# A change to a kernel

A Trainium2 kernel in raw Bass. Each change is traced through the code before it is run; then its result is given, and at the end why.

## The inputs

From the reference program:

~~~python
D_MODEL = 2048
BATCH = 1
SEQ = 512
DEPTH = 1
MIX_W = D_MODEL
ATT_W = MIX_W // 2
HEAD_DIM = 128
N_ATT_HEADS = ATT_W // HEAD_DIM
CONV_W = MIX_W // 4
CONV_TAPS = 3
POOL_W = MIX_W - ATT_W - CONV_W
POOL_WINDOWS = (2, 4, 8, 16)
POOL_GROUP = POOL_W // len(POOL_WINDOWS)
Q_BLOCK = 128
LN_EPS = 1e-5
DEEPNORM_ALPHA = (2 * DEPTH) ** 0.25
DEEPNORM_BETA = (8 * DEPTH) ** -0.25
IN_WIDTHS = (ATT_W, ATT_W, ATT_W, ATT_W, N_ATT_HEADS,
             CONV_W, CONV_W, CONV_W, CONV_W, POOL_W, POOL_W)
IN_W = sum(IN_WIDTHS)
IN_SPLITS = tuple(sum(IN_WIDTHS[:i + 1]) for i in range(len(IN_WIDTHS) - 1))
CHUNK = 64
D_MIX = D_MODEL
ATTN_WIDTH = D_MIX // 2
SSD_WIDTH = D_MIX - ATTN_WIDTH
ATTN_HEAD_DIM = 128
ATTN_Q_HEADS = ATTN_WIDTH // ATTN_HEAD_DIM
ATTN_KV_HEADS = 2
ROPE_THETA = 500000.0
ROPE_PARTIAL_DIV = 4
IDX_HEADS = 16
IDX_HEAD_DIM = 64
IDX_TOPK_MAX = 256
SSD_HEAD_DIM = 64
SSD_HEADS = SSD_WIDTH // SSD_HEAD_DIM
SSD_GROUPS = 4
SSD_STATE = 128
SSD_CONV = 4
def setup_inputs(seed=0):
    out = dict(first_inputs(seed))
    for name, value in second_inputs(seed + 1).items():
        if name != "x":
            out[name + "_2"] = value
    return out
def setup_inputs(seed=0):
    import zlib
    import numpy as np
    out = dict(_drawn_inputs(seed))
    spreads = {}
    factors = {'pool_scale': 4.027, 'conv_b_2': 8.0, 'd_skip_2': 2.692, 'ln_b_2': 5.569}
    for name, (base, spread) in spreads.items():
        noise = np.random.default_rng([zlib.crc32(name.encode()), seed]).standard_normal(out[name].shape)
        drawn = base * np.exp(spread * noise) if base else spread * noise
        out[name] = __import__('jax').numpy.asarray(drawn.astype(out[name].dtype))
    for name, factor in factors.items():
        out[name] = (out[name] * factor).astype(out[name].dtype)
    return out
~~~

## The kernel

This version passes the check below. Parts that the changes do not touch are left out, as marked.

~~~python
from contextlib import ExitStack, contextmanager
import concourse.bass as bass
from concourse import mybir
import numpy as np
P = 128
S = 512
D = 2048
QB = S // P
KT = D // P
UNIT = 1024
UK = UNIT // P
HEADS = 8
SSD_HEADS = 16
# ... lines 14 to 17 left out
ALPHA = 2.0 ** 0.25
# ... lines 19 to 28 left out
T_IDX = T_SSD + 6 * GROUPS
T_KV = T_IDX + 8
T_HEAD2 = T_KV + 4
T_BACK2 = T_HEAD2 + 2 * HEADS
# ... lines 33 to 40 stand in the diff
SEVEN = ["S3", "A22", "S2", "A11", "S1", "A12", "S4"]
HALVES = [(of, pair) for of in SEVEN for pair in range(2)]
UNITS = 4 * len(HALVES)
SPLIT = range(1, 40, 2)
STREAMED = {"A11": 0, "A12": 8, "S4": 16}
MADE_UNITS = {"A22": 0, "S2": 8, "S3": 16, "S1": 24}
MADE = 32
BLOCKS_OF = {"S3": ["C21", "C22"], "A22": ["C21"], "S2": ["C21", "C22", "C12"], "A11": ["C21", "C22", "C11", "C12"],
             "S1": ["C22", "C12"], "A12": ["C11"], "S4": ["C12"]}
FIRST_OF = {"C21": "S3", "C22": "S3", "C12": "S2", "C11": "A11"}
# ... lines 51 to 63 stand in the diff
NPAR = 0
for _name, _n in (("b_f", 1), ("conv_w", 12), ("pool_scale", 4), ("conv_w2", 64), ("conv_b2", 16),
                  ("dt_bias", 1), ("a_log", 1), ("d_skip", 8), ("norm_w", 8), ("inv_count", 16), ("ln1_g", KT), ("ln1_b", KT)):
    PC[_name] = NPAR
# ... lines 68 to 70 left out
        self.eng, self.sem, self.n, self.off = eng, sem, 0, 0
# ... lines 72 to 84 left out
def at(i, n=1):
# ... lines 86 to 89 left out
SECOND_SLOTS = list(range(UK, KT)) + list(range(UK))
EARLY = [8, 6]
def block_kernel(nc, x_t, x_rows, w_fg, stream, params, pool_w, ln1, ln2, rope_idx, rope_qk, out):
    fp32, fp32r = mybir.dt.float32, mybir.dt.float32r
    ACT, ALU, AX = mybir.ActivationFunctionType, mybir.AluOpType, mybir.AxisListType.X
    MULT, ADD, SUB, MIN, MAX = ALU.mult, ALU.add, ALU.subtract, ALU.min, ALU.max
# ... lines 96 to 100 left out
    with ExitStack() as ctx:
        def sb(name, shape, dt=fp32):
            return ctx.enter_context(nc.sbuf_tensor(name, shape, dt))
        def sem(name):
            return ctx.enter_context(nc.semaphore(name))
        planes_hi = sb("planes_hi", [P, KT, S], fp32r)
        planes_lo = sb("planes_lo", [P, KT, S], fp32r)
        feats_at = nc.sbuf_base
        feats = sb("feats", [P, KT, S])
# ... lines 110 to 127 left out
        bias = sb("bias", [P, QB, S])
        probs = sb("probs", [P, QB, S])
# ... lines 130 to 151 left out
        rowsum = sb("rowsum", [P, QB])
        rinv = sb("rinv", [P, QB])
# ... lines 154 to 159 left out
        sum_hi = [nc.alloc_sbuf_tensor_at(f"sum_hi{i}", [P, UK, S // 2], fp32r, offset=a) for i, a in enumerate((kT_at, wide_at))]
        sum_lo = [nc.alloc_sbuf_tensor_at(f"sum_lo{i}", [P, UK, S // 2], fp32r, offset=a) for i, a in enumerate((qT_at, probsT_at))]
# ... lines 162 to 167 left out
        def sum_of(name, lo=False):
# ... lines 169 to 200 left out
        def sum_src(part):
            name, k0, k1 = part[:2], int(part[3]), int(part[5])
# ... lines 203 to 207 left out
        def row(r):
            return feats[:, 4 * r:4 * r + 4, :].rearrange("p a b -> p (a b)")
        def half_row(r, i):
            return row(r)[:, HALF * i:HALF * i + HALF]
        def norm_part(r, i):
            return row(r)[:, NORM_CUTS[r][i]:NORM_CUTS[r][i + 1]]
# ... lines 214 to 227 left out
        HALF_SETS = [B[0:2], B[2:4], [ACC[1], ACC[0]], [O, M]]
        SET_OF = [0, 1, 2, 3, 0, 1, 2, 3, 0, 1, 2, 3, 2, 3]
        TURNED = [B, B, B, [O, M, B[0], B[1]]]
# ... lines 231 to 237 left out
        hi_ready, lo_ready, unit_used = sem("hi_ready"), sem("lo_ready"), sem("unit_used")
# ... lines 239 to 246 left out
        plane_hi, planes_ready = sem("plane_hi"), sem("planes_ready")
# ... lines 248 to 252 left out
        probs_ready, probs_scaled = sem("probs_ready"), sem("probs_scaled")
# ... lines 254 to 258 left out
        pair_loaded = [sem("pair_loaded0"), sem("pair_loaded1")]
        sums_stored = [sem("sums_stored0"), sem("sums_stored1")]
        sums_made = sem("sums_made")
        planes_summed, sum_cut, sums_ready, parts_taken = sem("planes_summed"), sem("sum_cut"), sem("sums_ready"), sem("parts_taken")
# ... lines 263 to 268 stand in the diff
        rows_scaled = sem("rows_scaled")
        rest_normed, rows_summed = sem("rest_normed"), sem("rows_summed")
        rows_turned, rows_stored = sem("rows_turned"), sem("rows_stored")
        rest_scaled, act_scaled, bank_scaled = sem("rest_scaled"), sem("act_scaled"), sem("bank_scaled")
# ... lines 273 to 293 left out
        def _(sp):
# ... lines 295 to 297 left out
            def load_x(c):
                k0, k1 = X_CUTS[c]
                sp.dma_start(feats[:, k0:k1, :], x_t[:, k0:k1, :]).then_inc(x_loaded[c], 16)
            sp.dma_start(raw[:, 2, 0:S], stream[0:1, :, 0:S].rearrange("u p n -> p (u n)")).then_inc(half_loaded, 16)
            load_x(1)
            load_x(2)
            sp.dma_start(raw[:, 2, S:UNIT], stream[0:1, :, S:UNIT].rearrange("u p n -> p (u n)")).then_inc(raw_loaded[2], 16)
# ... lines 305 to 311 left out
            sp.wait_ge(planes_ready, UK + 4)
            load(1, 2)
            load(1, 3)
            def load_next(m, s, made=0):
                sp.wait_ge(lo_ready, 4 * m + s - 7)
                load(m, s, made)
            first_pair = 2 * T_BACK1 - 2
            def load_pair(t):
                b = PAIR_BUF[t]
                before = max([g for g in range(t) if PAIR_BUF[g] == b], default=-1)
                sp.wait_ge(sums_stored[b], 64 * PAIR_BUF[:t].count(b)) if before >= 0 else sp.wait_ge(feat_done, HEADS)
                if t == 1:
                    sp.wait_ge(second_stored, 64 * 2 * UK)
                for src, dst in zip((first_pair, stream.shape[0] - 8, first_pair + 8, first_pair + 16), pair_units[b]):
                    sp.dma_start(dst, stream[src + t:src + t + 1, :, :].rearrange("u p n -> p (u n)")).then_inc(pair_loaded[b], 16)
            def store_sums(t):
                sp.wait_ge(sums_made, t + 1)
                for of, src in zip(("S2", "S1", "A22", "S3"), pair_units[PAIR_BUF[t]]):
                    k = MADE_UNITS[of] + t
                    sp.dma_start(sums_dram[k:k + 1, :, :].rearrange("u p n -> p (u n)"), src).then_inc(sums_stored[PAIR_BUF[t]], 16)
            def load_back(tile, u):
                m, s = tile // 2, 2 * (tile % 2) + u
                n = 2 * (tile - T_BACK1) + u
                if n - 4 in SPLIT:
                    sp.wait_ge(split_ready, SPLIT.index(n - 4) + 1)
# ... lines 337 to 339 left out
                if n in (0, 4):
                    sp.wait_ge(sums_stored[0], 64 * (4 if n == 0 else 5))
                    sp.wait_ge(sums_stored[1], 64 * 3)
                sp.wait_ge(lo_ready, 4 * m + s - 7)
                of, pair = HALVES[n // 4]
# ... lines 345 to 350 left out
                sp.dma_start(raw[:, s, :], src.rearrange("u p n -> p (u n)")).then_inc(raw_loaded[s], 16)
            second = stream.shape[0] - 40
            def load_round(unit, k, t):
                if not isinstance(t, int) or t:
                    sp.wait_ge(second_stored, 64 * t)
# ... lines 356 to 358 left out
            def store_round(unit, k, t):
                sp.wait_ge(second_made, t + 1)
# ... lines 361 to 369 left out
            def load_back2(tile, u):
                m, s = tile // 2, 2 * (tile % 2) + u
                n = 2 * (tile - T_BACK2) + u
                if n - 4 in SPLIT2:
                    sp.wait_ge(split_ready, len(SPLIT) + SPLIT2.index(n - 4) + 1)
                sp.wait_ge(lo_ready, 4 * m + s - 7)
                of, pair = HALVES2[n // 4]
# ... lines 377 to 382 left out
                sp.dma_start(raw[:, s, :], src.rearrange("u p n -> p (u n)")).then_inc(raw_loaded[s], 16)
            def load_decay(g, of, bufs):
                for r in range(4):
                    row = SSD_HEADS * of + 4 * g + r
                    sp.dma_start(bufs[r], decay_dram[row:row + 1, :].to_broadcast([P, S])).then_inc(decay_loaded[of][r], 16)
# ... lines 388 to 413 left out
            for g in range(GROUPS):
                for u in range(12):
                    if u == 2 * p0:
                        if g:
                            sp.wait_ge(ssd_mm, MM_STEPS * (g - 1) + 9)
                        else:
                            sp.wait_ge(decay_kept, 32)
# ... lines 421 to 424 left out
            with sp.Fori(m0 + 2 + 3 * GROUPS, T_BACK2 // 2) as m:
                for s in range(4):
                    load_next(m, s, MADE)
            for tile in range(T_BACK2, T_END):
# ... lines 429 to 437 stand in the diff
            step = Steps(pool, pool_steps)
            def select(ap, op, fill, base, pattern, mult):
                step(nc.gpsimd.affine_select(out=ap, in_=ap, compare_op=op, fill=fill, base=base,
# ... lines 441 to 487 left out
        def _(pe):
# ... lines 489 to 493 left out
            def project_first():
                parts = {0: 1, 4: 2, UK: 3}
                for e in range(KT):
# ... lines 497 to 499 left out
                    pe.wait_ge(plane_hi, e + 1)
                    hi, lo = w_hi[:, 2 + u, P * k:P * k + P], w_lo[:, 2 + u, P * k:P * k + P]
# ... lines 502 to 505 left out
                    pe.wait_ge(planes_ready, e + 1)
# ... lines 507 to 515 left out
                last.then_inc(unit_used, 2)
            def project(tile, acc_before, planes_cut=None, after={}):
# ... lines 518 to 520 left out
                for u in range(2):
                    s = 2 * p + u
                    pe.wait_ge(lo_ready, 4 * m + s - 3)
                    for k in range(UK):
                        e = u * UK + k
                        if planes_cut is not None:
                            pe.wait_ge(planes_ready, planes_cut(e))
                        hi, lo = w_hi[:, s, P * k:P * k + P], w_lo[:, s, P * k:P * k + P]
# ... lines 529 to 531 left out
                        if k == UK - 1:
                            last.then_inc(unit_used, 1)
                        if e in after:
                            after[e]()
            def project_half(tile, half, acc_before=None, after_unit={}):
# ... lines 537 to 540 left out
                for u in range(2):
# ... lines 542 to 544 left out
                    for k in range(UK):
                        e = u * UK + k
                        if e % 4 == 0:
                            pe.wait_ge(planes_ready, 32 + 4 * (2 * half + 1) + e // 4 + 1)
                        hi, lo = w_hi[:, s, P * k:P * k + P], w_lo[:, s, P * k:P * k + P]
# ... lines 550 to 552 left out
                    if half == 1:
                        last.then_inc(unit_used, 1)
                    if u in after_unit:
                        after_unit[u]()
            def head_turn(a):
                for i in range(QB):
                    pe.wait_ge(probs_scaled, 4 * a + i + 1)
# ... lines 560 to 605 left out
            warm.then_inc(unit_used, 2)
# ... lines 607 to 647 left out
            def unit_products(h, n, i):
                of, u, dst = HALVES[h][0], n % 4, HALF_SETS[SET_OF[h]][i][:, :]
                s = 2 * tile_at(T_BACK1, n // 2)[1] + n % 2
                for k in range(2):
                    hi, lo = w_hi[:, s, S * k:S * k + S], w_lo[:, s, S * k:S * k + S]
# ... lines 653 to 657 left out
            def wait_unit(n):
                m, p = tile_at(T_BACK1, n // 2)
                if n in SPLIT:
                    pe.wait_ge(split_ready, SPLIT.index(n) + 1)
                else:
                    pe.wait_ge(lo_ready, 4 * m + 2 * p + n % 2 - 3)
            def project_sevens(after_unit):
                for h, (of, pair) in enumerate(HALVES):
# ... lines 666 to 674 left out
                    for u in range(4):
                        n = 4 * h + u
                        wait_unit(n)
                        if of[0] == "S":
                            part = [c for c in CUT if c[:2] == of and int(c[3]) < 2 * u + 2][-1]
                            pe.wait_ge(sums_ready, CUT.index(part) + 1)
                        if of in ("A11", "A22"):
                            pe.wait_ge(planes_ready, 16 + (UK if of == "A22" else 0) + 2 * u + 2)
                        for i in range(2):
                            last = unit_products(h, n, i)
                        last.then_inc(unit_used, 1)
# ... lines 686 to 688 left out
                for i in range(2):
                    for n in range(4 * h, 4 * h + 4):
# ... lines 691 to 693 left out
                        if i:
                            last.then_inc(unit_used, 1)
                        elif n == 4 * h + 3:
                            last.then_inc(rows_summed, 1)
# ... lines 698 to 704 stand in the diff
                return planes_hi[:, e, rows], planes_lo[:, e, rows]
            def unit_products2(h, n, i):
                of, u, dst = HALVES2[h][0], n % 4, SETS2[SET2_OF[h]][i][:, :]
                s = 2 * tile_at(T_BACK2, n // 2)[1] + n % 2
                onto = of in ("A11", "S2", "S4")
                for k in range(2):
                    hi, lo = w_hi[:, s, S * k:S * k + S], w_lo[:, s, S * k:S * k + S]
                    a_hi, a_lo = left_side2(of, 2 * u + k, i)
                    mm(dst, a_hi, hi, u == 0 and k == 0 and of not in ("S2", "S4"), False, onto)
                    mm(dst, a_hi, lo, False, False, onto)
                    last = mm(dst, a_lo, hi, False, u == 3 and k == 1, onto)
                return last
            def wait_unit2(n):
                m, p = tile_at(T_BACK2, n // 2)
                if n in SPLIT2:
                    pe.wait_ge(split_ready, len(SPLIT) + SPLIT2.index(n) + 1)
                else:
                    pe.wait_ge(lo_ready, 4 * m + 2 * p + n % 2 - 3)
            def project_sevens2(after_unit):
                for h, (of, pair) in enumerate(HALVES2):
# ... lines 725 to 728 left out
                    if h >= 4:
                        before = max(g for g in range(h) if SET2_OF[g] == SET2_OF[h])
                        pe.wait_ge(parts_taken, 15 + before + 1)
                    if h == len(HALVES2) - 1:
                        break
                    for u in range(4):
# ... lines 735 to 742 stand in the diff
                            last = unit_products2(h, n, i)
                        last.then_inc(unit_used, 1)
                        if n in after_unit:
                            after_unit[n]()
                h = len(HALVES2) - 1
                for i in range(2):
                    for n in range(4 * h, 4 * h + 4):
# ... lines 750 to 752 left out
                        if i:
                            last.then_inc(unit_used, 1)
                        elif n == 4 * h + 3:
                            last.then_inc(rows_summed, 1)
            def turn_rows(r, blocks=range(4)):
                pe.wait_ge(rows_scaled, r + 1)
                pe.wait_ge(rest_scaled, r + 1)
                for b in blocks:
                    if r == 0:
                        pe.wait_ge(parts_taken, 10)
                    elif r < 3 or b >= 2:
                        pe.wait_ge(planes_ready, 32 + 4 * (r - 1) + (b if r < 3 else b - 2) + 1)
# ... lines 765 to 788 left out
            def idx_scores(t, i):
# ... lines 790 to 799 left out
                for half in range(2):
                    lanes = slice(64 * half, 64 * half + 64)
                    bank = scores_of(t, i, half)
                    if t == NARROW + 1 and bank is M:
                        pe.wait_ge(ssd_exp, EXP_STEPS * (GROUPS - 1) + 5)
                    mm(bank[:, 0:n], QI[t][lanes, P * i:n], k_idx[lanes, 0:n]).then_inc(idx_scored, 1)
# ... lines 806 to 835 left out
            def ssd_heads(g, pair):
                pe.wait_ge(ssd_vec, VEC_STEPS * g + 10 + 2 * pair)
# ... lines 838 to 909 left out
            pe.wait_ge(acc_taken, T_BACK2 - SK)
            project_sevens2({3: lambda: head_turn(a), 7: lambda: head_pv(a, 1, B[0])})
        @block.scalar
        def _(act):
            step = Steps(act, act_steps)
            def signal(ins, s, value):
                ins.then_inc(s, 1)
                act.wait_ge(s, value)
# ... lines 918 to 920 left out
            def round_unit(m, s, value=None, used=None):
                act.wait_ge(unit_used, 4 * m + s - 3 if used is None else used)
# ... lines 923 to 929 left out
            def take(tile, dst, count, func=ACT.Copy):
                m, p = tile
                act.wait_ge(unit_used, 4 * m + 2 * p + 2)
# ... lines 933 to 937 left out
            def head_exps(a):
                for i in range(QB):
                    n = P * (i + 1)
                    act.wait_ge(logits_ready, 4 * a + i + 1)
                    signal(nc.scalar.activation(probs[:, i, 0:n], probs[:, i, 0:n], ACT.Exp, bias=nmax[:, i:i + 1],
                                                scale=-1.0, accum_out=rowsum[:, i:i + 1]),
                           probs_ready, 4 * a + i + 1)
            def load_cum_row(a):
                act.dma_start(cum_rows, cum_dram[a:a + 1, :].to_broadcast([P, S])).then_inc(cum_loaded, 16)
            def cut_hi(k, value, cols=slice(0, S)):
                signal(nc.scalar.activation(planes_hi[:, k, cols], feats[:, k, cols], ACT.Copy), plane_hi, value)
            def cut_second(start, end):
                for n in range(start, end):
                    signal(nc.scalar.activation(planes_hi[:, n, :], feats[:, SECOND_SLOTS[n], :], ACT.Copy), plane_hi, 48 + n + 1)
            def cut_early(blk, first, after_four=None):
                act.wait_ge(unit_used, 2 * first - 1)
                if blk:
                    act.wait_ge(planes_summed, len(SUMMED) + 1)
# ... lines 956 to 962 left out
            act.dma_start(feats[:, 0:1, :], x_t[:, 0:1, :]).then_inc(x_loaded[0], 16)
# ... lines 964 to 994 left out
            signal(nc.scalar.activation(xs, M[0:HEADS, :], ACT.Identity,
                                        bias=par[0:HEADS, PC["b_f"]:PC["b_f"] + 1]), acc_taken, 1)
# ... lines 997 to 1059 left out
            def cut_sum(part):
# ... lines 1061 to 1063 left out
                if name == "S1":
                    act.wait_ge(unit_used, 2 * T_BACK1)
                if name == "S4":
                    act.wait_ge(unit_used, 2 * T_BACK1 + 8)
                act.wait_ge(planes_summed, SUMMED.index(part) + 1)
                signal(nc.scalar.activation(sum_of(name)[:, k, :], sum_src(part), ACT.Copy), sum_cut, CUT.index(part) + 1)
            def load_affine(half):
                for i in range(2):
                    act.dma_start(wide[:, HALF * i:HALF * i + HALF], ln1[i:i + 1, HALF * half:HALF * half + HALF].to_broadcast([P, HALF]))\
                        .then_inc(ln1_loaded, 16)
            def store_resid():
# ... lines 1075 to 1088 stand in the diff
                act.wait_ge(feat_done, HEADS + 4 + n)
                take(t, pool_gate, T_POOL + 2 * n + 1, ACT.Silu)
                if n == 3:
                    for part in CUT[:4]:
# ... lines 1093 to 1101 left out
            def back_and_norm(blk, first, rows_in):
                def round_back(n):
                    m, p = tile_at(first, n // 2)
                    round_unit(m, 2 * p + n % 2)
                def round_range(start, end):
                    for n in range(start, end):
                        round_back(n)
# ... lines 1109 to 1111 left out
                act.wait_ge(unit_used, 2 * first)
                if blk == 0:
# ... lines 1114 to 1128 left out
                    for n in range(9, 44):
                        round_back(n)
                        if n == 11:
                            cut_sum("S2 7:8")
                        if n == 17:
                            cut_sum("S1 0:4")
                            cut_sum("S1 4:8")
                        if n == 20:
                            act.wait_ge(planes_ready, 32)
                            act.wait_ge(planes_summed, len(SUMMED))
                            load_rows(2, [row(2), row(3)])
                        if n == 21:
                            cut_sum("S4 0:4")
                            cut_sum("S4 4:8")
                else:
# ... lines 1144 to 1149 stand in the diff
                    for i in range(2):
                        act.dma_start(probs[:, 2 * i:2 * i + 2, :], col_blocks(2 + i, 0)).then_inc(resid_loaded[1], 16)
                    round_back(7)
                    act.wait_ge(feat_done, 31)
                    cut_second(8, 12)
                    round_back(8)
                    cut_second(12, 15)
                    round_range(9, 12)
                    act.wait_ge(feat_done, 32)
                    cut_second(15, KT)
# ... lines 1160 to 1184 stand in the diff
                    act.wait_ge(var_ready, n)
                    signal(nc.scalar.activation(rstd[:, r, 0:1], mv[:, r, 1:2], ACT.Sqrt, bias=EPS), root_ready, n)
                def scale_rows(r, part):
                    n = 4 * blk + r + 1
                    act.wait_ge(rstd_ready, n)
                    signal(nc.scalar.activation(part, part, ACT.Identity, bias=rstd[:, r, 1:2], scale=rstd[:, r, 0:1]),
# ... lines 1191 to 1197 stand in the diff
                    for b in blocks:
                        n, bank = 4 * r + b + 1, TURNED[r][b]
                        if b < 2:
                            act.wait_ge(rows_turned, n)
                            for k in range(4):
                                cols, e = bank[:, P * k:P * k + P], 4 * b + k
                                ins = nc.scalar.activation(cols, cols, ACT.Identity,
                                                           bias=par[:, PC["ln1_b"] + e:PC["ln1_b"] + e + 1],
                                                           scale=par[:, PC["ln1_g"] + e:PC["ln1_g"] + e + 1])
# ... lines 1207 to 1212 left out
                if blk == 0:
# ... lines 1214 to 1224 left out
                    for n in range(51, 57):
                        round_back(n)
                    root(2)
                    round_back(57)
                    scale_rows(2, half_row(2, 0))
                    round_back(58)
                    root(3)
                    round_back(59)
                    scale_rows(3, half_row(3, 0))
                    cut_turned(2)
                    cut_turned(3)
                    act.wait_ge(unit_used, 2 * T_MISC)
# ... lines 1237 to 1245 stand in the diff
                    store_rows(3)
            back_and_norm(0, T_BACK1, x_rows)
            SK = BACK_TILES
            act.wait_ge(planes_ready, 48)
            turn_round(tile_at(T_MISC, 0))
            R = [bias[0:SSD_HEADS, k, :] for k in range(4)]
# ... lines 1252 to 1254 left out
            signal(nc.scalar.activation(R[1], R[1], ACT.Ln, bias=1.0), prep_turn, 2)
# ... lines 1256 to 1266 left out
            def ssd_tile(it, k):
# ... lines 1268 to 1285 left out
                elif k >= 4:
                    if it >= 2:
                        act.wait_ge(feat_done, 16 + 2 * (it - 1))
                    if it == 1:
                        act.wait_ge(rows_stored, STORED[0])
# ... lines 1291 to 1320 left out
            for it in range(GROUPS + 1):
                for k in range(6):
# ... lines 1323 to 1328 left out
                    if it == 1 and k == 0:
                        act.wait_ge(rows_stored, STORED[0])
# ... lines 1331 to 1392 left out
        def _(dve):
            V = nc.vector
            step = Steps(dve, dve_steps)
            def signal(ins, s, value):
                ins.then_inc(s, 1)
                dve.wait_ge(s, value)
            def stt(o, a, scalar, b, op0, op1):
                return V.scalar_tensor_tensor(out=o, in0=a, scalar=scalar, in1=b, op0=op0, op1=op1)
            def waited():
                dve.sem_inc(waits_passed, 1)
            def col(name, i=0):
                return par[:, at(PC[name] + i)]
            def cut_lo(k, value):
                dve.wait_ge(plane_hi, value)
# ... lines 1407 to 1416 stand in the diff
                step(V.tensor_sub(b22, b22, b12))
                step(V.tensor_sub(b12, b12, b11))
                step(V.tensor_add(b11, b11, b22))
                signal(V.tensor_sub(b21, b21, b11), second_made, t + 1)
            def logit_bias(a):
                dve.wait_ge(cum_loaded, 16 * (a + 1))
                for i in range(QB):
                    n = P * (i + 1)
                    step(stt(bias[:, i, 0:n], cum_rows[:, 0:n], cumN[:, i, at(a)], causal[:, S - n:S], SUB, ADD))
# ... lines 1426 to 1431 left out
            def head_scale(a):
                for i in range(QB):
                    n = P * (i + 1)
                    dve.wait_ge(probs_ready, 4 * a + i + 1)
                    step(V.reciprocal(rinv[:, i:i + 1], rowsum[:, i:i + 1]))
                    signal(V.tensor_scalar(probs[:, i, 0:n], probs[:, i, 0:n], rinv[:, i:i + 1], None, MULT),
                           probs_scaled, 4 * a + i + 1)
# ... lines 1439 to 1544 left out
            def cut_pairs(start, end):
                for n in range(start, end, 2):
                    k, cols = slice(n, n + 2), LEFT if n < UK else slice(0, S)
                    dve.wait_ge(plane_hi, 16 + n + 2)
                    V.tensor_sub(planes_lo[:, k, cols], feats[:, k, cols], planes_hi[:, k, cols].bitcast(fp32)).then_inc(planes_ready, 2)
                    dve.wait_ge(planes_ready, 16 + n + 2)
            def sum_planes(part):
                name, k0, k1 = part[:2], int(part[3]), int(part[5])
                a11, a21 = feats[:, k0:k1, LEFT], feats[:, k0:k1, RIGHT]
                a12, a22 = feats[:, UK + k0:UK + k1, LEFT], feats[:, UK + k0:UK + k1, RIGHT]
                s3, s2 = (sum_x[i][:, k0:k1, :] for i in (1, 0))
# ... lines 1556 to 1565 left out
            def read_half(h, rows=range(2), value=None):
                of, pair = HALVES[h]
                for i in rows:
                    for block in BLOCKS_OF[of]:
# ... lines 1570 to 1572 left out
                        dst, bank = whole if LAST_OF[block] == of else kept, HALF_SETS[SET_OF[h]][i][:, :]
# ... lines 1574 to 1587 left out
            def half_done(h):
                dve.wait_ge(unit_used, 2 * T_BACK1 + 4 * (h + 1))
            def less_last():
                step(V.tensor_sub(sum_x[0][:, 7:8, :], feats[:, 7:8, RIGHT], feats[:, 7:8, LEFT]))
            def low_sum(part):
                name, k, n = part[:2], slice(int(part[3]), int(part[5])), CUT.index(part) + 1
                dve.wait_ge(sum_cut, n)
# ... lines 1595 to 1636 left out
            def back_and_norm(blk, first):
# ... lines 1638 to 1709 left out
                def scales(r):
                    n = r + 1
                    dve.wait_ge(root_ready, n)
                    step(V.reciprocal(rstd[:, r, 0:1], rstd[:, r, 0:1]))
                    signal(V.tensor_scalar(rstd[:, r, 1:2], mv[:, r, 0:1], rstd[:, r, 0:1], -1.0, MULT, MULT),
                           rstd_ready, n)
                def norm_rows(r):
                    for i in range(len(NORM_CUTS[r]) - 1):
                        c0, c1 = NORM_CUTS[r][i], NORM_CUTS[r][i + 1]
                        part = norm_part(r, i)
                        step(stt(part, part, mv[:, r, 0:1], gamma[:, c0:c1], SUB, MULT))
                        if i == 0:
# ... lines 1722 to 1728 stand in the diff
                def scale_turned(r):
                    for b in (2, 3):
                        dve.wait_ge(rows_turned, 4 * r + b + 1)
                        for k in range(4):
                            cols, e = TURNED[r][b][:, P * k:P * k + P], 4 * b + k
                            ins = V.tensor_scalar(cols, cols, col("ln1_g", e), col("ln1_b", e), MULT, ADD)
                        signal(ins, bank_scaled, 2 * r + b - 1)
                def cut_turned(r, blocks=range(4)):
                    for b in blocks:
                        n = 32 + 4 * r + b + 1
                        dve.wait_ge(plane_hi, n)
                        signal(V.tensor_sub(planes_lo[:, 4 * b:4 * b + 4, P * r:P * r + P],
# ... lines 1741 to 1743 left out
                def read_second(h, rows=range(2), value=None):
                    of, pair = HALVES2[h]
                    for i in rows:
                        bank = SETS2[SET2_OF[h]][i][:, :]
                        c11, c12 = (feats[:, 4 * (2 + i) + 2 * pair + c, :] for c in range(2))
                        c21, c22 = (feats[:, 4 * i + 2 * pair + c, :] for c in range(2))
                        known = []
                        if of == "A11":
                            kept = probs[:, 2 * i + pair, :]
                            ins = stt(kept, kept, ALPHA, bank, MULT, ADD)
                        elif of == "S3":
                            ins = V.tensor_copy(bias[:, 2 * i + pair, :], bank)
# ... lines 1756 to 1766 stand in the diff
                        else:
                            ins = V.tensor_add(c11, probs[:, 2 * i + pair, :], bank)
                            known = [(2 + i, 0, c11)]
                        if i == rows[-1]:
                            signal(ins, parts_taken, 15 + (value or h + 1))
                        else:
                            step(ins)
                        for r, c, whole in known:
                            step(V.bn_stats(stats[:, r, 2 * pair + c, :], whole))
                def split_second(n):
                    tile = T_BACK2 + n // 2
                    s = 2 * (tile % 2) + n % 2
                    dve.wait_ge(hi_ready, 4 * (tile // 2) + s - 3)
                    signal(V.tensor_sub(w_lo[:, s, :], raw[:, s, :], w_hi[:, s, :].bitcast(fp32)), split_ready,
# ... lines 1781 to 1855 stand in the diff
                    norm_rows(2)
                    second_done(13)
                    read_second(13, [1], 15)
                    known2(3)
# ... lines 1860 to 1881 left out
            dve.wait_ge(unit_used, 2 * T_MISC + 2)
# ... lines 1883 to 1893 left out
            for c in range(QB):
                chunk, end = slice(P * c, P * c + P), P * c + P - 1
# ... lines 1896 to 1913 left out
            def conv_tile(n):
# ... lines 1915 to 1919 left out
                dve.wait_ge(unit_used, 2 * (T_SSD + n) + 2)
# ... lines 1921 to 2021 left out
            for it in range(1, GROUPS + 1):
# ... lines 2023 to 2028 left out
                if it == 1:
                    dve.wait_ge(rows_stored, STORED[0])
# ... lines 2031 to 2099 left out
            for r in range(TOPK // 8):
# ... lines 2101 to 2109 left out
                for i in range(1, QB):
# ... lines 2111 to 2113 left out
                    V.max(top8[:, i, :], bias[:, i, 0:n]).then_inc(keys_found, 1)
                for i in range(1, QB):
                    n = P * (i + 1)
                    dve.wait_ge(keys_found, 3 * r + i)
                    V.match_replace(bias[:, i, 0:n], top8[:, i, :], bias[:, i, 0:n], TAKEN).then_inc(keys_taken, 1)
# ... lines 2119 to 2134 left out
            signal(V.tensor_sub(feats[:, UK:KT, RIGHT], feats[:, UK:KT, LEFT], feats[:, UK:KT, RIGHT]), planes_summed, len(SUMMED) + 1)
# ... lines 2136 to 2139 left out
            head2(HEADS - 1)
            cut_second(0, 4)
            head_finish(2 * HEADS - 2, HEADS - 2, 23 + HEADS, T_HEAD2 - SK + 2 * HEADS - 2)
            a = 2 * HEADS - 1
# ... lines 2144 to 2150 stand in the diff
    rot = cols // 4
    half = rot // 2
    f32 = np.float32
    inv = np.power(f32(500000.0), -np.arange(half, dtype=f32) * f32(2.0) / f32(rot), dtype=f32)
# ... lines 2155 to 2185 left out
    back = back_units(a["w_out"][0], WEIGHT_ORDER)
# ... lines 2187 to 2238 left out
~~~

## The check

Each version is built for the chip and then run in the instruction-level simulator with its race detector on. The run must end, and the outputs must be finite and agree with the reference within bounds. A version can fail by a data race, a semaphore race, a deadlock, NaN or inf, wrong values, a read of memory that it has not written, or a refusal by the build. The simulator fills memory that was never written with NaN and refuses most reads of bytes that still belong to an earlier tile.

## Change 1, to the kernel above

~~~diff
--- before.py
+++ after.py
@@ -33,8 +33,9 @@
 T_END = T_BACK2 + 28
 ROUNDS = T_END // 2
 HALF = D // 2
-NORM_CUTS = [(0, 1024, D)] * (QB - 1) + [(0, 1024, 1536, D)]
-STORED = [16 * QB, 16 * QB + 16 * (2 * QB + 1)]
+NORM_CUTS = [(0, D), (0, D), (0, 1024, D), (0, 1024, 1536, D)]
+PARTS_BEFORE = [sum(len(c) - 1 for c in NORM_CUTS[:r]) for r in range(QB + 1)]
+STORED = [16 * QB, 16 * QB + 16 * PARTS_BEFORE[QB]]
 BACK_TILES = 28
 STORES_AT = [T_CONV + 9 + 2 * t for t in range(6)] + [T_CONV + 20, T_BACK1 + 1]
 LOADS_AT = [T_CONV + 10 + 2 * t for t in range(5)] + [T_CONV + 21]
@@ -51,13 +52,13 @@
 LAST_OF = {"C21": "A11", "C22": "S1", "C11": "A12", "C12": "S4"}
 SUMMED = ["S3 0:4", "S3 4:8", "S2 0:4", "S2 4:7", "S2 7:8", "S1 0:4", "S1 4:8", "S4 0:4", "S4 4:8"]
 CUT = ["S3 0:4", "S3 4:8", "S2 0:4", "S2 4:7", "S2 7:8", "S1 0:4", "S1 4:8", "S4 0:4", "S4 4:8"]
-HALVES2 = [(of, pair) for of in ["A11", "S3", "S2", "S4", "S1", "A22", "A12"] for pair in range(2)]
-SET2_OF = [0, 1, 2, 3, 0, 1, 0, 1, 2, 3, 0, 1, 2, 3]
+HALVES2 = [(of, pair) for of in ["A11", "S3", "S2", "S1", "A22", "S4", "A12"] for pair in range(2)]
+SET2_OF = [0, 1, 2, 3, 0, 1, 2, 3, 2, 3, 0, 1, 2, 3]
 STREAMED2 = {"A11": 0, "A12": 16, "S4": 24}
-SPLIT2 = []
+SPLIT2 = [13, 17, 21, 25, 29, 31, 35, 39, 43, 47, 51, 55]
 SECOND_HALF_AT = 2
-CUT2 = ["S2 0:4", "S2 4:8", "S4 0:4", "S4 4:8", "S1 0:4", "S1 4:8"]
-SUMMED2 = ["S3", "S2 0:4", "S2 4:8", "S4", "S1"]
+CUT2 = ["S2", "S1", "S4"]
+SUMMED2 = ["S3", "S2", "S1", "S4"]
 LEFT, RIGHT = slice(S // 2, S), slice(0, S // 2)
 X_CUTS = [(0, 1), (1, 2)] + [(k, k + 2) for k in range(2, KT, 2)]
 PC = {}
@@ -263,6 +264,7 @@
         split_ready = sem("split_ready")
         pool_in, pool_done = sem("pool_in"), sem("pool_done")
         resid_loaded = [sem("resid_loaded0"), sem("resid_loaded1")]
+        rinv_ready = sem("rinv_ready")
         ln_loaded, resid_made = sem("ln_loaded"), sem("resid_made")
         second_loaded, second_made, second_stored = sem("second_loaded"), sem("second_made"), sem("second_stored")
         var_ready, root_ready, rstd_ready = sem("var_ready"), sem("root_ready"), sem("rstd_ready")
@@ -429,9 +431,8 @@
                 load_back2(tile, 0)
                 load_back2(tile, 1)
             for r in range(2):
-                for i in range(2):
-                    sp.wait_ge(rest_normed, 2 * r + i + 1)
-                    sp.dma_start(out[P * r:P * r + P, NORM_CUTS[r][i]:NORM_CUTS[r][i + 1]], norm_part(r, i)).then_inc(rows_stored, 16)
+                sp.wait_ge(rest_normed, r + 1)
+                sp.dma_start(out[P * r:P * r + P, :], row(r)).then_inc(rows_stored, 16)
             sp.wait_ge(rows_stored, STORED[1])
         @block.gpsimd
         def _(pool):
@@ -698,7 +699,7 @@
             def left_side2(of, e, i):
                 left = slice(2 * P + P * i, 2 * P + P * i + P)
                 right = slice(P * i, P * i + P)
-                if of in ("S1", "S2"):
+                if of in ("S4", "S2"):
                     return [t[0][:, e, right] for t in (sum_hi, sum_lo)]
                 e += UK if of in ("A12", "A22") else 0
                 rows = left if of in ("A11", "A12") else right
@@ -735,8 +736,7 @@
                         n = 4 * h + u
                         wait_unit2(n)
                         if of in ("S2", "S4", "S1"):
-                            part = [c for c in CUT2 if c[:2] == of and int(c[3]) < 2 * u + 2][-1]
-                            pe.wait_ge(sums_ready, len(CUT) + CUT2.index(part) + 1)
+                            pe.wait_ge(sums_ready, len(CUT) + CUT2.index(of) + 1)
                         elif of != "S3":
                             pe.wait_ge(planes_ready, 48 + 2 * u + 2 if of == "A11" else 64)
                         for i in range(2):
@@ -1075,14 +1075,13 @@
                 act.wait_ge(resid_made, 2)
                 for r in range(QB):
                     act.dma_start(h_rows[P * r:P * r + P, :], row(r)).then_inc(rows_stored, 16)
-            def cut_sum2(part):
-                name, k = part[:2], slice(int(part[3]), int(part[5]))
+            def cut_sum2(name):
                 if name != "S2":
-                    act.wait_ge(unit_used, 2 * T_BACK2 + (16 if name == "S4" else 24))
-                act.wait_ge(planes_summed, len(SUMMED) + max(i for i, c in enumerate(SUMMED2) if c == part or c == name) + 1)
-                src = feats[:, k, LEFT] if name == "S4" else feats[:, UK + k.start:UK + k.stop, LEFT if name == "S1" else RIGHT]
-                dst = planes_hi[:, k, RIGHT] if name == "S4" else sum_hi[0][:, k, :]
-                signal(nc.scalar.activation(dst, src, ACT.Copy), sum_cut, len(CUT) + CUT2.index(part) + 1)
+                    act.wait_ge(unit_used, 2 * T_BACK2 + (16 if name == "S1" else 24))
+                act.wait_ge(planes_summed, len(SUMMED) + SUMMED2.index(name) + 1)
+                dst = planes_hi[:, 0:UK, RIGHT] if name == "S1" else sum_hi[0][:, :, :]
+                signal(nc.scalar.activation(dst, feats[:, UK:KT, LEFT if name == "S1" else RIGHT], ACT.Copy), sum_cut,
+                       len(CUT) + CUT2.index(name) + 1)
             for n in range(4):
                 t = tile_at(T_POOL, 2 * n)
                 turn_round(t)
@@ -1144,6 +1143,11 @@
                     a = 2 * HEADS - 1
                     cut_second(EARLY[1], 8)
                     head_exps(a)
+                    for i in range(QB):
+                        n = P * (i + 1)
+                        act.wait_ge(rinv_ready, i + 1)
+                        signal(nc.scalar.activation(probs[:, i, 0:n], probs[:, i, 0:n], ACT.Copy, scale=rinv[:, i:i + 1]),
+                               probs_scaled, 4 * a + i + 1)
                     round_range(4, 7)
                     round_probs(a)
                     act.wait_ge(rows_stored, STORED[0])
@@ -1160,25 +1164,19 @@
                     act.dma_start(gamma, ln2[0:1, :].to_broadcast([P, D])).then_inc(ln_loaded, 16)
                     act.dma_start(beta, ln2[1:2, :].to_broadcast([P, D])).then_inc(ln_loaded, 16)
                     round_range(12, 14)
-                    cut_sum2("S2 0:4")
-                    round_back(14)
-                    cut_sum2("S2 4:8")
-                    round_range(15, 21)
-                    cut_sum2("S4 0:4")
-                    round_back(21)
-                    cut_sum2("S4 4:8")
-                    round_range(22, 24)
-                    act.wait_ge(sums_ready, len(CUT) + 4)
+                    cut_sum2("S2")
+                    round_range(14, 20)
+                    cut_sum2("S1")
+                    round_back(20)
+                    act.wait_ge(planes_summed, len(SUMMED) + len(SUMMED2))
                     load_rows(0, [row(0), row(1)])
-                    round_range(24, 29)
-                    cut_sum2("S1 0:4")
-                    round_back(29)
-                    cut_sum2("S1 4:8")
-                    round_range(30, 32)
-                    act.wait_ge(sums_ready, len(CUT) + 6)
+                    round_range(21, 28)
+                    cut_sum2("S4")
+                    round_back(28)
+                    act.wait_ge(sums_ready, len(CUT) + len(CUT2))
                     for i in range(2):
                         act.dma_start(feats[:, 4 * (2 + i) + 1:4 * (2 + i) + 4:2, :], col_blocks(2 + i, 1)).then_inc(resid_loaded[1], 16)
-                    round_range(32, 52)
+                    round_range(29, 44)
                 load_table(ACT.Sqrt)
                 def root(r):
                     n = 4 * blk + r + 1
@@ -1191,7 +1189,7 @@
                            rows_scaled, n)
                 def store_rows(r):
                     for i in range(len(NORM_CUTS[r]) - 1):
-                        act.wait_ge(rest_normed, 2 * r + i + 1)
+                        act.wait_ge(rest_normed, PARTS_BEFORE[r] + i + 1)
                         act.dma_start(out[P * r:P * r + P, NORM_CUTS[r][i]:NORM_CUTS[r][i + 1]], norm_part(r, i))\
                             .then_inc(rows_stored, 16)
                 def cut_turned(r, blocks=range(4)):
@@ -1237,9 +1235,8 @@
                     load_affine(0)
                 else:
                     root(0)
-                    round_back(52)
                     root(1)
-                    round_range(53, 56)
+                    round_range(44, 56)
                     root(2)
                     root(3)
                     store_rows(2)
@@ -1407,10 +1404,11 @@
                 signal(V.tensor_sub(planes_lo[:, k, :], feats[:, k, :], planes_hi[:, k, :].bitcast(fp32)),
                        planes_ready, value)
             def cut_second(start, end):
-                for n in range(start, end):
-                    dve.wait_ge(plane_hi, 48 + n + 1)
-                    signal(V.tensor_sub(planes_lo[:, n, :], feats[:, SECOND_SLOTS[n], :], planes_hi[:, n, :].bitcast(fp32)),
-                           planes_ready, 48 + n + 1)
+                slot = SECOND_SLOTS[start]
+                dve.wait_ge(plane_hi, 48 + end)
+                V.tensor_sub(planes_lo[:, start:end, :], feats[:, slot:slot + end - start, :],
+                             planes_hi[:, start:end, :].bitcast(fp32)).then_inc(planes_ready, end - start)
+                dve.wait_ge(planes_ready, 48 + end)
             def sum_round(t):
                 dve.wait_ge(second_loaded, 64 * (t + 1))
                 b11, b12, b21, b22 = (wide[:, S * i:S * i + S] for i in range(4))
@@ -1722,7 +1720,7 @@
                             dve.wait_ge(root_ready, QB + r + 1)
                             step(V.reciprocal(rstd[:, r, 0:1], rstd[:, r, 0:1]))
                         signal(stt(part, part, rstd[:, r, 0:1], beta[:, c0:c1], MULT, ADD),
-                               rest_normed, 2 * r + i + 1)
+                               rest_normed, PARTS_BEFORE[r] + i + 1)
                 def scale_rest(r):
                     part = half_row(r, 1)
                     signal(V.tensor_scalar(part, part, rstd[:, r, 0:1], rstd[:, r, 1:2], MULT, ADD), rest_scaled, r + 1)
@@ -1756,11 +1754,12 @@
                         elif of == "S2":
                             ins = V.tensor_add(bias[:, 2 * i + pair, :], bias[:, 2 * i + pair, :], bank)
                         elif of == "S4":
-                            ins = stt(c12, c12, ALPHA, bank, MULT, ADD)
+                            ins = V.tensor_add(c12, c12, bank)
+                            known = [(2 + i, 1, c12)]
                         elif of == "S1":
                             step(V.tensor_add(c22, c22, bank))
-                            ins = V.tensor_add(c12, c12, bank)
-                            known = [(i, 1, c22), (2 + i, 1, c12)]
+                            ins = stt(c12, c12, ALPHA, bank, MULT, ADD)
+                            known = [(i, 1, c22)]
                         elif of == "A22":
                             ins = V.tensor_add(c21, c21, bank)
                             known = [(i, 0, c21)]
@@ -1781,75 +1780,81 @@
                            len(SPLIT) + SPLIT2.index(n) + 1)
                 def second_done(h):
                     dve.wait_ge(unit_used, 2 * T_BACK2 + 4 * (h + 1))
-                def sum_planes2(part):
-                    name = part[:2]
-                    k0, k1 = (int(part[3]), int(part[5])) if len(part) > 2 else (0, UK)
-                    heads, ssd = slice(k0, k1), slice(UK + k0, UK + k1)
+                def sum_planes2(name):
+                    a11, s2 = feats[:, UK:KT, LEFT], feats[:, UK:KT, RIGHT]
+                    a12, a22 = feats[:, 0:UK, LEFT], feats[:, 0:UK, RIGHT]
                     if name == "S2":
-                        ins = V.tensor_sub(feats[:, ssd, RIGHT], feats[:, heads, RIGHT], feats[:, ssd, RIGHT])
-                    elif name == "S4":
-                        ins = V.tensor_sub(feats[:, heads, LEFT], feats[:, heads, LEFT], feats[:, ssd, RIGHT])
+                        ins = V.tensor_sub(s2, a22, s2)
+                    elif name == "S1":
+                        ins = V.tensor_add(a11, a11, s2)
                     else:
-                        ins = V.tensor_add(feats[:, ssd, LEFT], feats[:, ssd, LEFT], feats[:, ssd, RIGHT])
-                    signal(ins, planes_summed, len(SUMMED) + SUMMED2.index(part) + 1)
-                def low_sum2(part):
-                    name, k, n = part[:2], slice(int(part[3]), int(part[5])), len(CUT) + CUT2.index(part) + 1
+                        ins = V.tensor_sub(s2, a12, s2)
+                    signal(ins, planes_summed, len(SUMMED) + SUMMED2.index(name) + 1)
+                def low_sum2(name):
+                    n = len(CUT) + CUT2.index(name) + 1
                     dve.wait_ge(sum_cut, n)
-                    src = feats[:, k, LEFT] if name == "S4" else feats[:, UK + k.start:UK + k.stop, LEFT if name == "S1" else RIGHT]
-                    lo, hi = (planes_lo[:, k, RIGHT], planes_hi[:, k, RIGHT]) if name == "S4" else (sum_lo[0][:, k, :], sum_hi[0][:, k, :])
-                    signal(V.tensor_sub(lo, src, hi.bitcast(fp32)), sums_ready, n)
+                    lo, hi = (planes_lo[:, 0:UK, RIGHT], planes_hi[:, 0:UK, RIGHT]) if name == "S1" else (sum_lo[0][:, :, :], sum_hi[0][:, :, :])
+                    signal(V.tensor_sub(lo, feats[:, UK:KT, LEFT if name == "S1" else RIGHT], hi.bitcast(fp32)), sums_ready, n)
                 def fold(r):
-                    for c in range(2):
-                        part = feats[:, 4 * r + c:4 * r + c + 3:2, :]
-                        step(stt(part, part, ALPHA, bias[:, 2 * r:2 * r + 2, :], MULT, ADD))
+                    part = feats[:, 4 * r:4 * r + 4, :].rearrange("p (a c) n -> p a c n", a=2)
+                    step(stt(part, part, ALPHA, bias[:, 2 * r:2 * r + 2, :].unsqueeze(2).to_broadcast([P, 2, 2, S]), MULT, ADD))
                 def known2(r):
                     signal(V.bn_aggr(mv[:, r, :], stats[:, r, :, :]), var_ready, QB + r + 1)
                 if blk == 0:
                     take_sevens()
                 else:
                     a = 2 * HEADS - 1
-                    cut_second(8, 15)
+                    cut_second(8, 12)
                     second_done(0)
                     dve.wait_ge(resid_loaded[1], 64)
                     read_second(0)
+                    cut_second(12, 15)
                     head_finish(a, HEADS - 1, 32, T_HEAD2 - SK + 2 * HEADS, B[0])
                     second_done(1)
                     read_second(1)
                     cut_second(15, KT)
-                    sum_planes2("S2 0:4")
-                    sum_planes2("S2 4:8")
-                    low_sum2("S2 0:4")
-                    low_sum2("S2 4:8")
-                    sum_planes2("S4")
+                    sum_planes2("S2")
+                    split_second(13)
+                    low_sum2("S2")
                     sum_planes2("S1")
                     second_done(2)
                     read_second(2)
+                    split_second(17)
+                    sum_planes2("S4")
                     second_done(3)
                     read_second(3)
-                    low_sum2("S4 0:4")
-                    low_sum2("S4 4:8")
+                    low_sum2("S1")
+                    split_second(21)
                     second_done(4)
                     read_second(4)
+                    split_second(25)
                     second_done(5)
                     read_second(5)
-                    low_sum2("S1 0:4")
-                    low_sum2("S1 4:8")
+                    low_sum2("S4")
                     dve.wait_ge(resid_loaded[0], 64)
                     fold(0)
+                    split_second(29)
                     fold(1)
+                    second_done(6)
+                    split_second(31)
                     dve.wait_ge(resid_loaded[1], 96)
-                    for h in range(6, 12):
+                    read_second(6)
+                    for h in range(7, 10):
                         second_done(h)
-                        if h > 6 and 4 * h + 7 in SPLIT2:
-                            split_second(4 * h + 7)
+                        split_second(4 * h + 7)
                         read_second(h)
                     known2(0)
                     known2(1)
                     dve.wait_ge(ln_loaded, 32)
                     norm_rows(0)
+                    second_done(10)
+                    split_second(47)
                     norm_rows(1)
-                    second_done(12)
-                    read_second(12)
+                    read_second(10)
+                    for h in (11, 12):
+                        second_done(h)
+                        split_second(4 * h + 7)
+                        read_second(h)
                     dve.wait_ge(rows_summed, 2)
                     read_second(13, [0], 14)
                     known2(2)
@@ -2144,7 +2149,9 @@
             cut_second(4, 6)
             head_softmax(a)
             cut_second(6, 8)
-            head_scale(a)
+            for i in range(QB):
+                dve.wait_ge(probs_ready, 4 * a + i + 1)
+                signal(V.reciprocal(rinv[:, i:i + 1], rowsum[:, i:i + 1]), rinv_ready, i + 1)
             low_probs(a, low2)
             back_and_norm(1, T_BACK2)
 def rope_table(rows, cols):
~~~

### Trace

1. Hunks in order.
- `NORM_CUTS`, `PARTS_BEFORE`, `STORED`: output part counts.
- `HALVES2`, `SET2_OF`, `SPLIT2`, `CUT2`, `SUMMED2`: half order, PSUM sets, units split on Vector, sum names.
- New semaphore `rinv_ready`.
- SP stores whole rows 0 and 1.
- `left_side2` and the `sums_ready` wait: S4 now in `sum_hi[0]`/`sum_lo[0]`, S1 in `planes[0:UK, RIGHT]`.
- ACT: `cut_sum2`, scaling of the last head's probs, rounding order, `store_rows`, roots.
- DVE: blocked `cut_second`, `rest_normed` values, S4/S1 reads, `sum_planes2`, `low_sum2`, `fold`, schedule, reciprocals only at the end.

2. Do the store counts agree? `PARTS_BEFORE` = [0,1,2,4,7]. `STORED[1]` = 64 + 112. Stores: SP 2, `store_rows(2)` 2, `store_rows(3)` 3, in all 7 × 16 = 112. `rest_normed` reaches 1, 2, then 3–4, then 5–7. SP's `r + 1` waits 1 and 2, each one whole row. ACT waits 3,4 and 5,6,7. The counts meet.

3. Is the algebra kept? `feats[UK:KT, RIGHT]` holds S3 = A11−A21 (signal 10). S2: `V.tensor_sub(s2, a22, s2)` = A22−S3 (11). S1: `a11 + s2` in LEFT (12). S4: `a12 - s2` in RIGHT (13). The old text formed the same values in other places. `cut_sum2` and `low_sum2` read LEFT for S1 and RIGHT otherwise, matching.

4. PSUM: S2 and S4 start with no clearing flag and need A11's bank. New sets: A11 h0,1 in 0,1; S3 2,3; S2 0,1; S1 2,3; A22 2,3; S4 h10,11 in 0,1; A12 2,3. Sets 0 and 1 hold A11+S2 untouched by other halves until S4, which accumulates onto them. S1, A22 and A12 start with the flag. By the Trainium skill's PSUM page the flag clears bits only in its own bank and quadrants. Two-engine access: h6 waits for part 2, h8 for part 6, h10 for part 4, h12 for part 8, through `max(g ...)`. DVE signals 15+h+1 in rising h, so no value is reused. Good.

5. C12: the load writes slots 9, 11, 13, 15. S1 does `stt(c12, c12, ALPHA, bank...)`, S4 adds afterwards, then stats on c12. The result is ALPHA·x + S1 + (A11+S2+S4), each once. C22 takes bias (S3+S2) through fold, then S1; C21 takes bias, then A22. Stats for rows 0,1 are complete after h9, where `known2(0)` and `known2(1)` stand. Row 2,3 stats complete with S4 and A12.

6. Overwrites. S1's planes replace S3's: `unit_used` 2*T_BACK2+16 covers h0..h3. S4 replaces S2 in `sum_hi[0]`: +24 covers h4,h5. The lo writes follow `sum_cut`. DVE's S4 sum destroys S2 only after `low_sum2("S2")`, which itself waited ACT's cut. The S1 sum replaces A11 after its planes were cut. Row loads over `feats[0:UK]` wait for `planes_summed` 13, the last reader of a12. Loads over slots 9..15 wait for `sums_ready` 12, the last `low_sum2`. Nothing is unordered.

7. `cut_second` ranges are (0,4),(4,6),(6,8),(8,12),(12,15),(15,16). None crosses 8, so `SECOND_SLOTS[start]` gives contiguous slots. ACT cuts up to 8 before `head_exps`, (8,12) after `round_back(7)`, (12,15) after `round_back(8)`. The latter needs n=4 used. PE's A11 needs only 56 on `planes_ready`, reached by (6,8). DVE now delays (12,15) past `read_second(0)`, which needs only n≤3 and the probs load. The first reader of 64 is A22. No cycle. The inside of `cut_early` is left out.

8. Probs. DVE's `signal(V.reciprocal(...), rinv_ready, i + 1)` follows `probs_ready`; ACT waits before reading `rinv` and writes probs. `probs_scaled` then rises 4a+1..4a+4 from ACT, after DVE's earlier increments, since its `rinv_ready` waits come later in DVE's order. PE's `head_turn` waits on those. A Copy with a [P,1] scale is legal as an ACTIVATE: the Trainium skill's ScalarE page gives scale as immediate or pointer. ACT loads probs only after `round_probs`.

9. Splits: DVE issues 13,17,21,25,29,31,35,39,43,47,51,55, exactly `SPLIT2` in order. First trips: 13 needs ACT `round_range(12,14)`, which precedes `cut_sum2("S2")`; PE needs it in h3. 17 needs n=13 used, rounded in `round_range(14,20)`. Then `low_sum2("S1")` needs round 19, so n=15 used: available. 21 needs n=17 used, after `load_rows`, whose sum 13 was issued earlier.

10. Middle: `low_sum2("S4")` needs round 27, so n=23 used, and `second_done(5)` is exactly 24 units. Round 27 needs nothing of DVE beyond split 25, which is before. Split 29: round 28 precedes ACT's wait on `sums_ready` 12, which DVE has given; round 29 needs n=25 used. Split 31 needs n=27 used, which is `second_done(6)`; h6 needs parts of h2 only. At h=7, split 35 needs n=31 used, as `second_done(7)` states; PE's h8 needs part 6, already read.

11. Last: ACT rounds to 43, then waits `root(0)` and `root(1)`. DVE reaches `known2` after h9 with split 43 only, so the variance signals come. `second_done(10)` needs n≤43, all rounded. Split 47 needs ACT past `root(1)`, already signalled. 51 and 55 follow `second_done(11)` and (12). `root(2)` comes after round 55. No cycle appears.

12. Could Pool also write `w_lo` for the new split units, or fail to count `lo_ready`? Pool's lines are left out. SP and PE both have printed `SPLIT2` branches that were idle before; this place stays open.

13. `fold`: slots 4r+2a+c with bias[2r+a] repeated over c; old slots 4r+c+2a took the same bias. The operands are [P,2,2,S], three free dimensions, with step 0 only in a source. Each input is in SBUF from partition 0, so Vector's quadrant warning is not met.

14. Weighing: accesses, counts and orders close on printed lines. The riskiest new access is S1 over S3's planes, closed by `act.wait_ge(unit_used, 2 * T_BACK2 + (16 ...))`. The remaining doubt is the unseen Pool handling of `SPLIT2`. The forecast is a pass.

Verdict before the run: it passes the check (chance of passing: 83 in 100).

### Result

The version was refused by the build.

~~~text
AssertionError: scalar_tensor_tensor: in1 lowers to [[2048, 128], [512, 2], [0, 2], [1, 512]], which has 3 free dimensions of more than one element; the compiler back end takes at most two besides the partition dimension (contiguous dimensions merge: slice or rearrange the operand so that they do, or issue one scalar_tensor_tensor per outer index) (the compiler back end: "ScalarTensorTensor instruction requires 2D or 3D inputs")
  line 2156, in _: back_and_norm(1, T_BACK2)
  line 1835, in back_and_norm: fold(0)
  line 1800, in fold: step(stt(part, part, ALPHA, bias[:, 2 * r:2 * r + 2, :].unsqueeze(2).to_broadcast([P, 2, 2, S]), MULT, ADD))
  line 1397, in stt: return V.scalar_tensor_tensor(out=o, in0=a, scalar=scalar, in1=b, op0=op0, op1=op1)
~~~

## Trying a fix

The build refuses the `stt` in `fold(0)` because `in1` has three free dimensions. `bias[:, 2 * r:2 * r + 2, :]` gives two slots 512 elements apart; `unsqueeze(2).to_broadcast([P, 2, 2, S])` puts a dimension of step 0 and count 2 between them and the run of 512. A step of 0 merges with neither neighbour, so `[512, 2], [0, 2], [1, 512]` remains, above the limit of two. `part` covers four adjacent slots and can merge, so `in1` alone is named. The change set this off by merging the loop over `c` into one instruction; `fold(1)` has the same form. Step 13 counted the three dimensions but did not hold them against a limit. A repair must issue one `stt` per `c`. No other printed operand of the change has three free dimensions.

~~~diff
--- before.py
+++ after.py
@@ -1797,6 +1797,7 @@
                     signal(V.tensor_sub(lo, feats[:, UK:KT, LEFT if name == "S1" else RIGHT], hi.bitcast(fp32)), sums_ready, n)
                 def fold(r):
-                    part = feats[:, 4 * r:4 * r + 4, :].rearrange("p (a c) n -> p a c n", a=2)
-                    step(stt(part, part, ALPHA, bias[:, 2 * r:2 * r + 2, :].unsqueeze(2).to_broadcast([P, 2, 2, S]), MULT, ADD))
+                    for c in range(2):
+                        part = feats[:, 4 * r + c:4 * r + c + 3:2, :]
+                        step(stt(part, part, ALPHA, bias[:, 2 * r:2 * r + 2, :], MULT, ADD))
                 def known2(r):
                     signal(V.bn_aggr(mv[:, r, :], stats[:, r, :, :]), var_ready, QB + r + 1)
~~~

For each `c`, `part` has two free dimensions, two slots 1024 elements apart and 512 elements, and the two adjacent `bias` slots merge into one run. The pair of instructions updates the same four slots once each with the same bias, and `step` follows each. Nothing printed waits on a count that this alters. What remains is a fault that the refusal hid: Pool's left-out handling of `SPLIT2`, or an order in the new schedule. Passing is the likelier outcome. Chance of passing: 80 in 100.

The patched version passed the check.

The run confirms the patched operand form and, for this check only, the rest of the change, including the `SPLIT2` handling that step 12 left open; the patched version was not run on a chip. The patch cures the fault for the check and gives up only the merged `fold`. "A repair must issue one `stt` per `c`" is too strict: one per outer index `a`, with the broadcast kept, also leaves two free dimensions.

## Why change 1 failed

The deciding rule comes from the build message: `scalar_tensor_tensor` takes at most two free dimensions of more than one element besides the partition dimension. Neighbouring dimensions of more than one element merge only when the outer step equals the inner step times the inner count, and the zero step between the steps 512 and 1 meets that on neither side.

Before the change, the loop `for c in range(2)` protected these lines: the bias operand had no broadcast dimension, and its two adjacent slots merged into one run.

On a chip. The build refuses this version, so no program exists and nothing reaches a chip.

The trace in hindsight. Step 13 reached the right line and went wrong there. It wrote "The operands are [P,2,2,S], three free dimensions, with step 0 only in a source", then tested only the quadrant warning. That three free dimensions are legal for `scalar_tensor_tensor` was assumed without a check.

It also treated both operands alike. Writing out step and count for each one and merging them would have separated `part`, which is one contiguous run, from the broadcast `bias`, before the run.

The weighing in step 14 named the S1 planes as the riskiest access and did not list the new operand form at all. Its remaining doubt, Pool's handling of `SPLIT2`, did not stop the patched version. The store counts of step 2 and the unit counts of steps 9 to 11 hold on recounting.

Two side remarks of the trace are inexact and did not decide the result. Step 3 wrote "The old text formed the same values in other places"; only S4 moved, from `feats[:, heads, LEFT]`, while S2 and S1 were formed in the same slots as now. Step 5 wrote "bias (S3+S2)"; the bank that S2's read adds already holds A11, as step 4 says, so `bias` holds S3+A11+S2.

To carry over. When a change gives a `scalar_tensor_tensor` a new operand pattern, for example by merging several calls into one with a broadcast, write each operand as step and count pairs, merge the contiguous ones, and check that at most two free dimensions of more than one element remain.
